# A change to a kernel

A Trainium2 kernel in raw Bass. Each change is traced through the code before it is run; then its result is given, and at the end why.

## The inputs

From the reference program:

~~~python
D_MODEL = 2048
BATCH = 1
SEQ = 512
DEPTH = 1
DEC_BATCH = 8
DEC_SEQ = 8
PAST_LEN = 4096
PAGE_SIZE = 128
CONV_DIM = D_MODEL
CONV_WIDTH = 3
GLA_HEADS = 4
GLA_DK_TOT = D_MODEL // 2
GLA_DV_TOT = D_MODEL
GLA_DK = GLA_DK_TOT // GLA_HEADS
GLA_DV = GLA_DV_TOT // GLA_HEADS
GLA_RANK = 16
GLA_TAU = 16.0
GLA_CHUNK = 64
NORM_EPS = 1e-6
SPLITS = (D_MODEL, D_MODEL, CONV_DIM, CONV_DIM, CONV_DIM, CONV_DIM,
          GLA_DK_TOT, GLA_DK_TOT, GLA_DV_TOT, GLA_DV_TOT, GLA_RANK)
IN_WIDTH = 2 * D_MODEL + 4 * CONV_DIM + 2 * GLA_DK_TOT + 2 * GLA_DV_TOT + GLA_RANK
kernel_name = "hybrid_shortconv_gla_step"
_drawn_inputs = setup_inputs
def setup_inputs(seed: int = 0) -> dict:
    key = jax.random.key(seed)
    ks = jax.random.split(key, 16)
    f32 = jnp.float32
    x_prompt = jax.random.normal(ks[0], (BATCH, SEQ, D_MODEL), f32)
    x_sample = jax.random.normal(ks[1], (DEC_BATCH, DEC_SEQ, D_MODEL), f32)
    state_conv = jax.random.normal(ks[2], (DEPTH, DEC_BATCH, CONV_WIDTH - 1, CONV_DIM), f32)
    state_gla = 0.5 * jax.random.normal(ks[3], (DEPTH, DEC_BATCH, GLA_HEADS, GLA_DK, GLA_DV), f32)
    norm_g = 1.0 + 0.02 * jax.random.normal(ks[4], (DEPTH, D_MODEL), f32)
    w_in = jax.random.normal(ks[5], (DEPTH, D_MODEL, IN_WIDTH), f32) * D_MODEL ** -0.5
    conv_w = jax.random.normal(ks[6], (DEPTH, CONV_WIDTH, CONV_DIM), f32) * CONV_WIDTH ** -0.5
    w_alpha2 = jax.random.normal(ks[7], (DEPTH, GLA_RANK, GLA_DK_TOT), f32) * GLA_RANK ** -0.5
    b_alpha = 0.01 * jax.random.normal(ks[8], (DEPTH, GLA_DK_TOT), f32)
    gla_norm_g = 1.0 + 0.02 * jax.random.normal(ks[9], (DEPTH, GLA_DV), f32)
    w_branch_a = jax.random.normal(ks[10], (DEPTH, CONV_DIM, D_MODEL), f32) * CONV_DIM ** -0.5
    w_branch_b = jax.random.normal(ks[11], (DEPTH, GLA_DV_TOT, D_MODEL), f32) * GLA_DV_TOT ** -0.5
    w_out = jax.random.normal(ks[12], (DEPTH, D_MODEL, D_MODEL), f32) * D_MODEL ** -0.5
    final_norm_g = 1.0 + 0.02 * jax.random.normal(ks[13], (D_MODEL,), f32)
    return {"x_prompt": x_prompt, "x_sample": x_sample, "state_conv": state_conv,
            "state_gla": state_gla, "norm_g": norm_g, "w_in": w_in, "conv_w": conv_w,
            "w_alpha2": w_alpha2, "b_alpha": b_alpha, "gla_norm_g": gla_norm_g,
            "w_branch_a": w_branch_a, "w_branch_b": w_branch_b, "w_out": w_out,
            "final_norm_g": final_norm_g}
def setup_inputs(seed=0):
    import zlib
    import numpy as np
    out = dict(_drawn_inputs(seed))
    spreads = {}
    factors = {'b_alpha': 8.0, 'gla_norm_g': 8.0, 'final_norm_g': 2.773}
    for name, (base, spread) in spreads.items():
        noise = np.random.default_rng([zlib.crc32(name.encode()), seed]).standard_normal(out[name].shape)
        drawn = base * np.exp(spread * noise) if base else spread * noise
        out[name] = __import__('jax').numpy.asarray(drawn.astype(out[name].dtype))
    for name, factor in factors.items():
        out[name] = (out[name] * factor).astype(out[name].dtype)
    return out
~~~

## The kernel

This version passes the check below. Parts that the changes do not touch are left out, as marked.

~~~python
from contextlib import ExitStack
import concourse.bass as bass
from concourse import mybir
ALU = mybir.AluOpType
ACT = mybir.ActivationFunctionType
AX_X = mybir.AxisListType.X
F32 = mybir.dt.float32
F32R = mybir.dt.float32r
U8 = mybir.dt.uint8
P = 128
EPS = 1e-6
TAU = 16.0
# ... lines 13 to 58 left out
def hybrid_kernel(nc, x_prompt, x_sample, state_conv, state_gla, norm_g, w_in, conv_w, w_alpha2,
# ... lines 60 to 62 left out
    D = x_prompt.shape[2]
    TP = x_prompt.shape[1]
    NS, LS = x_sample.shape[0], x_sample.shape[1]
    TS = NS * LS
    T = TP + TS
    H, DK, DV = state_gla.shape[2:]
    RANK = w_alpha2.shape[1]
    KT = D // P
    NT = TP // P
    KK, VV = DK // P, DV // P
    CH = KT // H
    UNIT = KT * P
    LR_LO = 32
    G_S = TP // 2
    KH = KT // 2
    SCALED_BY_DVE, SCALED_BY_ACT = (3, 0, 1), (4, 2)
    HALF = T // 2
    LAST = T - P
    S0 = P - TS
    NB = NT + NS
    assert (KT, NT, KK, VV, CH, TS, RANK) == (16, 4, 2, 4, 4, 64, 16)
    c_ga, c_gb, c_cb, c_cc, c_cx, c_cg = (n * D for n in range(6))
    c_q = 6 * D
    c_k = c_q + H * DK
    c_v = c_k + H * DK
    c_gg = c_v + H * DV
    c_lr = c_gg + H * DV
    w_in_k = w_in[0].rearrange("(k p) c -> p k c", p=P)
    w_in_h = w_in[0].rearrange("(h k p) c -> h p k c", h=2, p=P)
    w_a_h = w_branch_a[0].rearrange("(h k p) c -> h p k c", h=2, p=P)
    w_b_h = w_branch_b[0].rearrange("(h k p) c -> h p k c", h=2, p=P)
    w_o_h = w_out[0].rearrange("(k h p) c -> h p k c", h=2, p=P)
    xs_rows = x_sample.rearrange("s t d -> (s t) d")
    ys_rows = y_sample.rearrange("s t d -> (s t) d")
    zt_d = nc.dram_tensor("zt_d", [2, NPROD, P, KH, HALF], F32, kind="Internal").ap()
    zs_d = nc.dram_tensor("zs_d", [2, len(AHEAD[1]), 2, P, KH, HALF], F32, kind="Internal").ap()
    o_d = nc.dram_tensor("o_d", [KT, P, T], F32, kind="Internal").ap()
    c_d = nc.dram_tensor("c_d", [P, KT * 2 * NS + 64], F32, kind="Internal").ap()
    gate_d = nc.dram_tensor("gate_d", [2, KT, P, T], F32, kind="Internal").ap()
    ma_d = nc.dram_tensor("ma_d", [KT, P, T], F32, kind="Internal").ap()
    zw_d = nc.dram_tensor("zw_d", [len(WAY) - 1, P, KH, HALF], F32, kind="Internal").ap()
    zp_d = nc.dram_tensor("zp_d", [len(SPLIT_WAY), 2, P, KH, HALF], F32, kind="Internal").ap()
    rows_d = nc.dram_tensor("rows_d", [AWAY, P, (NT + 1) * 2 * P], F32, kind="Internal").ap()
    ctx = ExitStack()
    with ctx:
        arena_bytes = nc.sbuf_usable_end - nc.sbuf_base - 64
        arena_bytes -= arena_bytes % 32
        base = (nc.sbuf_base + 31) // 32 * 32
        ctx.enter_context(nc.sbuf_tensor("arena", [P, arena_bytes // 4], F32))
        size = {F32: 4, F32R: 4, U8: 1}
        cursor = {"at": base}
        def put(name, shape, dt):
            t = nc.alloc_sbuf_tensor_at(name, shape, dt, offset=cursor["at"])
            n = size[dt]
            for s in shape[1:]:
                n *= s
            cursor["at"] += (n + 31) // 32 * 32
            return t
        w_at = cursor["at"]
# ... lines 122 to 127 stand in the diff
            return nc.alloc_sbuf_tensor_at(name, [P, HU], dt, offset=at)
        piece_of = {"a11": [piece("pa11_0", raw_at[1]), piece("pa11_1", hi_at[1] + HU * 4)],
                    "a22": [piece("pa22_0", raw_at[1] + HU * 4), piece("pa22_1", raw_at[0] + HU * 4)],
                    "a21": [piece("pa21", hi_at[1])] * 2,
                    "a12": [piece("pa12", raw_at[0])] * 2}
        ring_at = [lo_at[1], hi_at[0], lo_at[0]]
        ring_hi = [piece(f"ring_hi{n}", ring_at[n], F32R) for n in range(RING)]
        ring_lo = [piece(f"ring_lo{n}", ring_at[n] + HU * 4, F32R) for n in range(RING)]
        ident = put("ident", [P, P], F32)
        gate_at = cursor["at"]
        gate_tile = put("gate_tile", [P, 2, T], F32)
        state_3 = nc.alloc_sbuf_tensor_at("state_3", [P, KK, DV], F32, offset=gate_at)
        assert KK * DV <= 2 * T
        conv_state = nc.alloc_sbuf_tensor_at("conv_state", [P, KT, 2 * NS], F32, offset=gate_at)
        mix_at = cursor["at"]
        mix_tile = put("mix_tile", [P, 2, T], F32)
        u_row = nc.alloc_sbuf_tensor_at("u_row", [P, 2, TP + 2], F32, offset=mix_at)
        stat = put("stat", [P, 64], F32)
        eps = put("eps", [P, 1], F32)
        v2_at = cursor["at"]
        v2 = put("v2", [P, 2, DV], F32R)
        q_state = nc.alloc_sbuf_tensor_at("q_state", [P, DV], F32, offset=v2_at)
        nsq = put("nsq", [P, P], F32)
        pair = put("pair", [P, TS], F32)
        e5, v_2, v_3, e1 = (nc.alloc_sbuf_tensor_at(f"part{n}", [P, HALF], F32, offset=v2_at + n * HALF * 4)
                            for n in range(4))
        assert v2_at + 4 * HALF * 4 <= cursor["at"]
        square_c = nc.alloc_sbuf_tensor_at("square_c", [P, 3 * P], F32, offset=v2_at)
        parts = put("parts", [P, (PAIRS_O + 1) * (NT + 1)], F32)
        y_at = cursor["at"]
        act_y = put("act_y", [P, KT, 2, T], F32R)
        y_end = cursor["at"]
        y_f32 = nc.alloc_sbuf_tensor_at("y_f32", [P, KT, 2, T], F32, offset=y_at)
        g_at = cursor["at"]
        act_x = put("act_x", [P, 4, 2, KH, HALF], F32R)
        x_f32 = nc.alloc_sbuf_tensor_at("x_f32", [P, 4, 2, KH, HALF], F32, offset=g_at)
        QUARTER = 2 * KH * HALF * 4
        arena_end = base + arena_bytes
        assert cursor["at"] <= arena_end, cursor["at"] - arena_end
        OUT_N = (NT + 1) * 2 * P
        out_rows = nc.alloc_sbuf_tensor_at("out_rows", [P, PLACES, OUT_N + 2 * P], F32, offset=g_at + 2 * QUARTER)
        back_y = nc.alloc_sbuf_tensor_at("back_y", [P, PLACES, NT + 1, T], F32,
                                         offset=y_at + (KH * 2 * T + HALF) * 4)
        back_x = nc.alloc_sbuf_tensor_at("back_x", [P, AWAY - PLACES, NT + 1, 2 * P], F32,
                                         offset=g_at + 3 * QUARTER)
        assert PLACES * (OUT_N + 2 * P) * 4 <= QUARTER and SLOTS[3][0:2] == ("y22", 3)
        gate_r = nc.alloc_sbuf_tensor_at("gate_r", [P, 2, T], F32R, offset=gate_at)
        mix_r = nc.alloc_sbuf_tensor_at("mix_r", [P, 2, T], F32R, offset=mix_at)
        cursor["at"] = g_at
        x_rows = put("x_rows", [P, NT + 1, D], F32)
        vec_rows = put("vec_rows", [P, P], F32)
        conv_rows = put("conv_rows", [2 * NS, D], F32)
        g_rows = put("g_rows", [P, D], F32)
        staging_end = cursor["at"]
        cursor["at"] = g_at
        cum = put("cum", [P, KK, T], F32)
# ... lines 184 to 187 left out
        LR_END = LR_ROWS[-1] + RANK
        lr_at = cursor["at"]
        lr_t = put("lr_t", [P, T], F32)
        lr_r = nc.alloc_sbuf_tensor_at("lr_r", [P, T], F32R, offset=lr_at)
# ... lines 192 to 203 left out
        sq_s = nc.alloc_sbuf_tensor_at("sq_s", [P, VV * TS], F32, offset=kd_one_at)
# ... lines 205 to 218 left out
        u_smp = nc.alloc_sbuf_tensor_at("u_smp", [P, 2, NS, LS + 2], F32, offset=g_at + 4 * QUARTER)
        assert g_at + 4 * QUARTER + 2 * NS * (LS + 2) * 4 <= arena_end
        square_b = nc.alloc_sbuf_tensor_at("square_b", [P, 2 * P], F32, offset=g_at + 4 * QUARTER)
# ... lines 222 to 226 left out
        sum_4, state_c = spare(3)[:, 0, :], spare(3)[:, 1, 0:KT * 2 * NS]
        tail_c, vec_c = spare(5)[:, 0, 0:KT * (2 * NS + 2)], spare(5)[:, 1, 0:64]
# ... lines 229 to 236 left out
        cbal, cconv, cgla = 0, 8, 8 + 3 * KT
        NVEC = cgla + VV
        G4 = 4
        NXT = (NT + 1) * (KT // G4)
# ... lines 241 to 247 left out
        raw_in = [sem(f"raw_in{n}") for n in range(2)]
        zeroed = sem("zeroed")
        hi_ready, lo_ready, code_done = sem("hi_ready"), sem("lo_ready"), sem("code_done")
# ... lines 251 to 326 left out
        def load_unit(sp, u, src, par):
            if u >= 2:
                wait_turn(sp, lo_ready, u - 1 + START)
            k, c = src.shape[1], src.shape[2]
            sp.dma_start(raw[par][:, :].rearrange("p (k c) -> p k c", k=k), src).then_inc(raw_in[par], 16)
        def round_hi(act, u, par, turns):
            act.wait_ge(raw_in[par], 16 * turns)
            if u == 2:
                act.wait_ge(code_done, 1)
            elif u > 2:
                act.wait_ge(half_done, 2 * (u - 2))
            nc.scalar.activation(w_hi[par][:, :], raw[par][:, :], ACT.Copy).then_inc(hi_ready, 1)
        def subtract_lo(dve, u, par):
            dve.wait_ge(hi_ready, u + 1)
            nc.vector.tensor_tensor(w_lo[par][:, :], raw[par][:, :], w_hi[par][:, :].bitcast(F32),
# ... lines 342 to 376 left out
            return (c21_act, sum(by_act[:u + 1])) if by_act[u] else (c21_dve, u + 1 - sum(by_act[:u + 1]))
        closing = [u < PAIR_A and FIRST[u][0] in ("g", "o") for u in range(NPAIR)]
        def closed_before(u):
            return sum(closing[:u])
        def gates_before(u, par):
            return sum(FIRST[v][0] in ("ga", "gb") for v in range(par, u, 2))
        def z_tile(u):
            kind, m = FIRST[u]
            return mix[(m + 1) % 2] if kind == "o" else gate_tile
        def product_at(g):
            return LAST_ORDER[g % NPROD] if g >= NG - NPROD else g % NPROD
        def end_of(u, p):
            return NPROD * u + (LAST_ORDER.index(p) if u == NPAIR - 1 else p) + 1
        def source_of(g):
            return "a11" if g >= NG - NPROD and product_at(g) == 5 else SOURCE[product_at(g)]
        def sums_before(g):
            return 4 * (g // NPROD) + (0, 1, 2, 2, 3, 4, 4)[product_at(g)]
        mix = [gate_tile, mix_tile]
        GATES_A = 16 * (PAIRS_B + 1)
        def raw_slice(p, k):
            return slot_of(SLOTS[3][p], 1, True)[:, k, :]
        def way(n):
            return y_f32[:, KH + n, 0, HALF:T]
        def made_at(m, p):
            if p == 0 or m == PAIRS_B - 1:
                return raw_slice(p, m)
            if p in WAY:
                return way(WAY[p])
            return mix_tile[:, 0, HALF:T]
        def high_at(p):
            return gate_r[:, 0, HALF:T] if p == 4 else gate_r[:, 1, 0:HALF]
        def low_at(p):
            return mix_r[:, 0, HALF:T] if p == 4 else mix_r[:, 1, 0:HALF]
        def c_split(order, p):
            return 4 + 2 * NPROD + MADE + max(n for n, c in enumerate(order) if c[1] == p) + 1
        def landed(p):
            return 16 * (2 + 2 * (p in AHEAD[0]) + 1 + (p in SPLIT_WAY or p == 1))
        def place(m):
            return (m + 1) % PLACES
        def rows_of(m, tiles, n0=0, n1=2):
            ap = out_rows[:, place(m), 0:OUT_N].rearrange("p (t c) -> p t c", c=2 * P)
            return ap[:, tiles[0]:tiles[-1] + 1, n0 * P:n1 * P]
        def parts_of_row(t):
            return ((0, back_y[:, :, t, 0:2 * P]), (PLACES * 2 * P, back_x[:, :, t, :]),
                    (AWAY * 2 * P, out_rows[:, :, t * 2 * P:(t + 1) * 2 * P]))
        def store_rows(eng, t, scaled, before, done):
            r0 = S0 if t == NT else 0
            to = ys_rows if t == NT else y_prompt[0, t * P:(t + 1) * P, :]
            for n, (c, part) in enumerate(parts_of_row(t)):
                eng.wait_ge(scaled, 3 * before + n + 1)
                w = part.shape[1] * 2 * P
                eng.dma_start(to[:, c:c + w].rearrange("t (q c) -> t q c", c=2 * P), part[r0:P]).then_inc(done, 16)
        @block.sync
        def _(sp):
            sp.dma_start(ident[:, :], const_f32[:, 0:P]).then_inc(ident_in, 16)
            sp.dma_start(g_rows[0:1, :], norm_g[0:1, :]).then_inc(g_in, 16)
            sp.dma_start(x_rows[:, 0, :], x_prompt[0, 0:P, :]).then_inc(x_in[0], 16)
# ... lines 434 to 440 stand in the diff
            def unit_src(u):
                i, s = divmod(u - U_BODY, NSTEP)
                if i == H:
                    return w_in_k[:, :, c_ga + s * P:c_ga + (s + 1) * P]
                n = s - STEPS.index(STEPS[s])
                c = {"k": c_k + i * DK, "q": c_q + i * DK, "v": c_v + i * DV}[STEPS[s]] + n * P
                return w_in_k[:, :, c:c + P]
            for u in range(U_BODY, U_O):
                load_unit(sp, u, unit_src(u), u % 2)
            def load_piece(u, name):
                half = (name in ("a12", "a22")) * 1
                c = tiles_of(u)[name in ("a21", "a22")] * P
                if u < PAIR_A:
                    c += {"c": c_cc, "x": c_cx, "b": c_cb, "g": c_cg, "o": c_gg, "ga": c_ga, "gb": c_gb}[FIRST[u][0]]
                    src = w_in_h[half][:, :, c:c + P]
                else:
                    src = (w_a_h, w_b_h, w_o_h)[phase_of(u) - 1][half][:, :, c:c + P]
                sp.dma_start(piece_of[name][u % 2][:, :].rearrange("p (k c) -> p k c", k=KH), src
                             ).then_inc(piece_in[name][u % 2], 16)
            def load_operand(f, p):
                slot = SLOTS[f + 1][p]
                if f == 2:
                    if p in SPLIT_WAY:
                        sp.wait_ge((t3_out, t2_out)[SPLIT_WAY.index(p)], 32 * (PAIRS_B - 1))
                        for b in range(2):
                            sp.dma_start(slot_of(slot, b).bitcast(F32)[:, 0:KH - 1, :],
                                         zp_d[SPLIT_WAY.index(p), b][:, 0:KH - 1, :]).then_inc(blk_in[p], 16)
                    else:
                        for k0, k1 in ((0, KH - 2), (KH - 2, KH - 1)) if p == 1 else ((0, KH - 1),):
                            sp.wait_ge(way_out, 32 * k1)
                            sp.dma_start(slot_of(slot, 1, True)[:, k0:k1, :],
                                         zw_d[WAY[p] - KH // 2][:, k0:k1, :]).then_inc(blk_in[p], 16)
                elif p in AHEAD[f]:
                    for b in range(2):
                        sp.dma_start(slot_of(slot, b).bitcast(F32), zs_d[f, AHEAD[f].index(p), b]).then_inc(blk_in[p], 16)
                else:
                    sp.dma_start(slot_of(slot, 1, True),
                                 zt_d[f, STORED.index(PRODUCTS[p].split()[1])]).then_inc(blk_in[p], 16)
            def load_operands(u, p0, p1):
                for p in range(p0, p1):
                    sp.wait_ge(prod_done, NPROD * (u - 1) + p)
                    load_operand(phase_of(u) - 1, p)
            for u in range(NPAIR):
                if u + 1 in (PAIR_A, PAIR_B):
                    sp.wait_ge(ahead_out, 32 * aheads(phase_of(u)))
                    load_operand(phase_of(u), 0)
                if u == 0:
                    sp.wait_ge(lo_ready, U_O - 1 + START)
                elif u == 1:
                    sp.wait_ge(half_done, NH - 2)
                else:
                    sp.wait_ge(part_lo, NPROD * (u - 2) + 6)
                load_piece(u, "a11")
                if u - 1 in (PAIR_A, PAIR_B, PAIR_C):
                    load_operands(u - 1, 4, NPROD)
                if u == 1:
                    sp.wait_ge(lo_ready, U_O + START)
                elif u > 1:
                    sp.wait_ge(part_lo, NPROD * (u - 2) + 7)
                load_piece(u, "a22")
                if u in (PAIR_A, PAIR_B):
                    load_operands(u, 1, 3)
                if u == PAIR_C:
                    load_operands(u, 1, 2)
                if u == 0:
                    sp.wait_ge(half_done, NH - 2)
                else:
                    sp.wait_ge(part_lo, NPROD * (u - 1) + 5)
                load_piece(u, "a21")
                if u == 0:
                    sp.wait_ge(lo_ready, U_O + START)
                else:
                    sp.wait_ge(part_lo, NPROD * (u - 1) + 6)
                load_piece(u, "a12")
                if u in (PAIR_A, PAIR_B, PAIR_C):
                    load_operands(u, 2 if u == PAIR_C else 3, 4)
            for t in SCALED_BY_DVE:
                store_rows(sp, t, y_dve, SCALED_BY_DVE.index(t), y_out_sp)
# ... lines 519 to 525 stand in the diff
            pool.dma_start(vec_rows[cgla:cgla + VV, :],
                           gla_norm_g[0].rearrange("(k p) -> k p", p=P)).then_inc(const_in, 16)
            pool.dma_start(conv_rows[:, :], state_conv[0].rearrange("s r d -> (s r) d")).then_inc(const_in, 16)
            for g in range(2):
                w = TS // 2
                for r in range(0, P, w):
                    pool.dma_start(seq_sel[r:r + w, g * (NS // 2):(g + 1) * (NS // 2)],
                                   const_f32[S0 + g * w:S0 + (g + 1) * w,
                                             P + T + g * (NS // 2):P + T + (g + 1) * (NS // 2)]).then_inc(const_in, 16)
            pool.dma_start(mask_stage, const_f32[:, P + T + NS:P + T + NS + NLEVEL * P]).then_inc(const_in, 16)
            pool.wait_ge(const_in, 16 * 13)
            pool.wait_ge(xt_done, NXT)
            def load_w2(i):
                for r0 in LR_ROWS:
                    pool.dma_start(w2_rows[r0:r0 + RANK, :], w_alpha2[0, :, i * DK:(i + 1) * DK]).then_inc(w2_in, 16)
            nc.gpsimd.memset(w2_rows[:, :], 0.0).then_inc(zeroed, 1)
            pool.wait_ge(zeroed, 2)
            pool.dma_start(reset[:, :], const_f32[:, P:P + T]).then_inc(reset_in, 16)
            load_w2(0)
            pool.wait_ge(cst_ready, 1)
            pool.dma_start(c_d[:, 0:KT * 2 * NS], conv_state[:, :, :].rearrange("p k r -> p (k r)")).then_inc(c_out, 16)
            pool.dma_start(c_d[:, KT * 2 * NS:], cvec[:, :]).then_inc(c_out, 16)
            def load_state(i, j):
                rows = state_gla[0, j, i, :, :].rearrange("(k p) v -> k p v", p=P)
                if NS * i + j >= SLOTS_S:
                    pool.wait_ge(st_out[j % SLOTS_S], KK * 16 * (NS // SLOTS_S * i + j // SLOTS_S))
                for kk in range(KK):
                    pool.dma_start(state_of(j)[:, kk, :], rows[kk]).then_inc(st_in[j // 2 % 2], 16)
            for j in range(SLOTS_S - 1):
                load_state(0, j)
            pool.wait_ge(c_out, 32)
            load_state(0, SLOTS_S - 1)
            for h in range(NH):
                i = head_at(h, 2)
                if i is not None and i + 1 < H:
                    pool.wait_ge(logits, i + 1)
                    load_w2(i + 1)
                i = head_at(h, 12)
                if i:
                    for j in range(SLOTS_S):
                        load_state(i, j)
                i, j = bit_at(h - 2, AT_SEQ)
                if i is not None:
                    rows = new_gla_sample[0, j, i, :, :].rearrange("(k p) v -> k p v", p=P)
                    for kk in range(KK):
                        pool.wait_ge(seq_upd, (i * NS + j) * KK + kk + 1)
                        pool.dma_start(rows[kk], state_of(j)[:, kk, :]).then_inc(st_out[j % SLOTS_S], 16)
                    if j + SLOTS_S < NS:
                        load_state(i, j + SLOTS_S)
                i = head_at(h, AT_CHUNK[NT - 1] + 2)
                if i is not None:
                    pool.wait_ge(chunk_state, (i + 1) * NT)
                    pool.dma_start(new_gla_prompt[0, 0, i, :, :].rearrange("(k p) v -> p k v", p=P),
                                   s_prompt[:, :, :]).then_inc(sp_out, 16)
                i, c = mean_at(h - 2)
                if i is not None:
                    w = P if c < NT else TS
# ... lines 583 to 636 left out
            pool.dma_start(state_c, c_d[:, 0:KT * 2 * NS]).then_inc(c_in, 16)
            pool.dma_start(vec_c, c_d[:, KT * 2 * NS:]).then_inc(c_in, 16)
# ... lines 639 to 755 left out
            first = 0 if turned else B
            return tokens.rearrange("p (c n) -> p c n", n=2 * B)[:, :, first:first + B]
        def of_both(tile, l, keys, ref=False):
            B = LEVELS[l]
            at = (0 if keys else MID) + ((B - 1 if keys else B) if ref else 0)
            first = tile[:, at:at + 1]
            return bass.AP(tensor=first.tensor, offset=first.offset,
                           ap=[list(first.ap[0]), [2 * B, MID // (2 * B)],
                               [(MID + 1 if ref else MID + B) if keys else -(MID + 1) if ref else B - MID, 2],
                               [0 if ref else 1, B]])
        def one_before(tile):
            first = tile[:, MID + 1:MID + 2]
            return bass.AP(tensor=first.tensor, offset=first.offset,
                           ap=[list(first.ap[0]), [2, MID // 2], [-(MID + 1), 2], [1, 1]])
        def blocks_of(tile, l, keys):
            B = LEVELS[l]
            return tile[:, 0 if keys else MID:MID if keys else TP].rearrange("p (c h n) -> p c h n", h=2, n=B)
        def row_blocks(g):
            W = TS // 2
            return [slice(r, r + W) for r in (S0 + g * W, g * W, P - (g + 1) * W, (1 - g) * W)]
        def prompt_blocks(t, n):
            return t[:, :, 0:TP].rearrange("p k (c n) -> p k c n", n=n)
        def sample_blocks(t, n):
            return t[:, :, TP:T].rearrange("p k (c n) -> p k c n", n=n)
        def lr_parts(h):
            first = bank[:, 2:4, :].rearrange("p b (q h t) -> p (b q) h t", q=2, h=2)
            w = P + TS
            return first[:, 0:NT - 1, h, :], bank[:, 0, h * w:(h + 1) * w]
        def lr_halves():
            return lr_t[:, 0:TP - P].rearrange("p (c t) -> p c t", c=NT - 1), lr_t[:, TP - P:T]
        def turned_group(t, g, n):
            if t == NT and g == 2:
                return bank[:, 0, 0:G4 * n]
            return acc[g // 2][:, g % 2 * 512:g % 2 * 512 + G4 * n]
        @block.scalar
        def _(act):
            A = nc.scalar.activation
            def row_squares(t):
                n = P if t < NT else TS
                act.wait_ge(x_in[t], 16)
                if t:
                    act.wait_ge(sq_done, t)
                A(w_lo[1][0:n, :], x_rows[0:n, t, :], ACT.Square,
                  accum_out=stat[0:n, t:t + 1]).then_inc(sq_done, 1)
            def row_roots(first, last):
                act.wait_ge(sq_done, last + 1)
                A(stat[:, 16 + first:17 + last], stat[:, first:last + 1], ACT.Sqrt, bias=eps[:, :], scale=1.0 / D
                  ).then_inc(rms_in, 1)
            def row_root(t):
                row_squares(t)
                if t < NT - 1:
                    row_roots(t, t)
                if t == NT:
                    row_roots(NT - 1, NT)
            act.wait_ge(eps_set, 1)
            A(stat[:, 40:41], eps[:, :], ACT.Sqrt)
            row_root(0)
# ... lines 813 to 819 stand in the diff
                    round_hi(act, 1, 1, 1)
                n = P if t < NT else TS
                for g in range(KT // G4):
                    act.wait_ge(xt_done, t * (KT // G4) + g + 1)
                    A(act_y[:, g * G4:(g + 1) * G4, 0, t * P:t * P + n],
                      turned_group(t, g, n).rearrange("p (k t) -> p k t", k=G4), ACT.Copy).then_inc(h_hi, 1)
            act.wait_ge(code_done, 1)
            A(lr_halves()[0], lr_parts(0)[0], ACT.Copy)
            A(lr_halves()[1], lr_parts(0)[1], ACT.Copy).then_inc(lr_saved, 1)
            def split_hi(g):
                u, p = g // NPROD, product_at(g)
                src = source_of(g)
                if p in (0, 3, 6):
                    act.wait_ge(piece_in[src][u % 2], 16 * (u // PER_BUF[src] + 1))
                else:
                    act.wait_ge(w_sum, sums_before(g))
                if g >= RING:
                    act.wait_ge(prod_done, g - RING + 1)
                A(ring_hi[g % RING][:, :], piece_of[src][u % 2][:, :], ACT.Copy).then_inc(part_hi, 1)
            def save_half(v):
                (i, n), j = divmod(v // 2, NSTEP), v % 2
                cols = slice(j * HALF, (j + 1) * HALF)
                act.wait_ge(half_done, v + 1)
                src = half_bank[v % 2][:, 0:HALF]
                if i == H:
                    if j == 0:
                        if n:
                            act.wait_ge(extra_out, 16 * n)
                        else:
                            act.wait_ge(v_turned, VV * H)
                    A(mix_tile[:, 1, cols], src, ACT.Sigmoid).then_inc(half_saved, 1)
                elif n < 4:
                    if i and n + j == 0:
                        act.wait_ge(gram_done, NLEVEL * i)
                    for of, to in half_parts(j):
                        if n < 2:
                            ins = A(qk[:, 1, n, to], src[:, of], ACT.Copy)
                        else:
                            ins = A(qk[:, 0, n - 2, to], src[:, of], ACT.Copy, scale=DK ** -0.5)
                    ins.then_inc(half_saved, 1)
                else:
                    m = n - 4
                    if m < 2:
                        act.wait_ge(kd_turned, 2 * i + 2)
                    else:
                        act.wait_ge(v_turned, VV * i + m - 1)
                    for of, to in half_parts(j):
                        ins = A(mix_tile[:, m % 2, to], src[:, of], ACT.Copy)
                    ins.then_inc(half_saved, 1)
            def chunk_outputs(i, c):
                act.wait_ge(chunk_mm, i * NCH + c + 1)
                ap = b_out.rearrange("p (v t) -> p v t", v=VV)
                if c >= PAIRED:
                    ap = ap[:, :, ::-1]
                if c:
                    act.wait_ge(ssq_ready, i * NCH + c)
# ... lines 876 to 880 left out
                A(o_c[:, c % 2, :, :], ap, ACT.Copy).then_inc(chunk_sq, 1)
# ... lines 882 to 887 left out
            def save_kd(i, n):
# ... lines 889 to 891 left out
                A(kd_rows[:, 2 * n:2 * n + 2, :], b_out, ACT.Copy).then_inc(kd_saved, 1)
            def save_keys(i):
# ... lines 894 to 896 left out
                A(kd_seq[:, :, :], b_keys.rearrange("p (g d) -> p g d", g=2), ACT.Copy).then_inc(key_hi, 1)
            def save_v(i, m):
# ... lines 899 to 902 left out
                A(v_rows[:, :, m * P:(m + 1) * P], two[:, 0:NCH * P].rearrange("p (t c) -> p t c", c=P), ACT.Copy
                  ).then_inc(v_saved, 1)
            def seq_values(i):
# ... lines 906 to 908 left out
                for g in range(2):
                    own, under, _, _ = row_blocks(g)
                    A(v2[own, g, :], v_rows[own, NT, :], ACT.Copy)
                    ins = A(v2[under, g, :], v_rows[own, NT, :], ACT.Copy)
                ins.then_inc(v2_hi, 1)
            def mask_keys(i, j):
# ... lines 915 to 919 left out
                A(kd_one[:, :], kd_seq[:, j // (NS // 2), :].bitcast(F32), ACT.Copy, scale=seq_sel[:, j:j + 1]
# ... lines 921 to 956 left out
            for h in range(NH):
# ... lines 958 to 969 left out
                if i is not None:
                    act.wait_ge(seq_mm, i * NS + NS)
                    A(q_state[:, :], b_smp, ACT.Copy).then_inc(inter_saved, 1)
# ... lines 973 to 999 left out
                if h % 2 == 0 and h + 2 < NH:
                    u = h // 2 + 2
                    round_hi(act, u, u % 2, u // 2 + 1)
                if h == NH - 2:
                    split_hi(0)
                if h - NH in (-6, -5, -2, -1):
                    q = {-6: 0, -5: 1, -2: 2, -1: 3}[h - NH]
                    act.wait_ge(x_raw, q + 1)
                    A(act_x[:, q, 1, :, :], x_f32[:, q, 0, :, :], ACT.Copy).then_inc(x_hi, 1)
# ... lines 1009 to 1011 left out
            def save(u, b, dst, p):
                act.wait_ge(prod_done, end_of(u, p))
                A(dst[:, :], psum_of(u)[b], ACT.Copy).then_inc(part_saved, 1)
# ... lines 1015 to 1031 left out
            def save_tails(r):
# ... lines 1033 to 1035 left out
                for b in range(4):
                    ins = A(tail_rows[b], acc[1][0:2 * NS + 2, b * 2 * P:(b + 1) * 2 * P], ACT.Copy)
                ins.then_inc(tail_saved, 1)
            def slice_hi(u, p):
                m = u - PAIR_B
                act.wait_ge(c_made, 2 * m + (1 if p == 4 else 2))
                A(high_at(p), made_at(m, p), ACT.Copy).then_inc(t_hi, 1)
            def rest_hi(n):
# ... lines 1044 to 1056 left out
                A(slot_of(SLOTS[3][p], 0)[:, k0:k1, :], src, ACT.Copy).then_inc(x_hi, 1)
# ... lines 1058 to 1066 left out
            def save_c21(u):
                act.wait_ge(prod_done, NPROD * u + NPROD)
                act.wait_ge(c11_read, u + 1)
                A(mix[u % 2][:, 1, 0:HALF], psum_of(u)[1], ACT.Copy, scale=-1.0).then_inc(c21_act, 1)
            for u in range(NPAIR):
                kind = kind_of(u)
                last = kind_of(u - 1) if u else "branch"
                for p in range(NPROD):
# ... lines 1075 to 1093 left out
                    if p == 0 and last == "c":
                        act.wait_ge(prod_done, NPROD * u)
                        A(c_tile[1][:, 0, :], psum_of(u - 1)[1], ACT.Copy).then_inc(c21_act, 1)
# ... lines 1097 to 1114 left out
                    for h, start in ((1, PAIR_A), (2, PAIR_B)):
                        q = SPLITS[h - 1].get(g - (start - 1) * NPROD)
                        if q is not None:
# ... lines 1118 to 1122 left out
                            A(slot_of(slot, 0), slot_of(slot, 1, True), ACT.Copy).then_inc(x_hi, 1)
                    m = u - PAIR_B
                    if 0 <= m < MADE and p == 5:
                        act.wait_ge(c11_read, u + 1)
                        A(slot_of(SLOTS[3][0], 0)[:, m, :], made_at(m, 0), ACT.Copy).then_inc(x_hi, 1)
                    if 0 < m < PAIRS_B and p == 0:
                        slice_hi(u - 1, 4)
                    if 0 < m < PAIRS_B and p == 1:
                        slice_hi(u - 1, 2)
                    for n, c in enumerate(C_HI):
                        if g - (PAIR_C - 1) * NPROD == c[0]:
                            rest_hi(n)
                    if u == PAIR_C and p == 2:
                        A(stat[:, 40:41], eps[:, :], ACT.Sqrt)
                    if u > PAIR_C and p == (5 if u < NPAIR - 1 else 4):
                        act.wait_ge(out_sum, 2 * (u - PAIR_C))
                        squares(u - 1 - PAIR_C, range(NT + 1), 0, 2, u - 1 - PAIR_C, u - 1 - PAIR_C)
            def root_out(tiles, count):
                act.wait_ge(mean_sq, count)
                A(stat[:, 16 + tiles[0]:16 + tiles[-1] + 1], stat[:, 8 + tiles[0]:8 + tiles[-1] + 1], ACT.Sqrt
                  ).then_inc(rms_out, 1)
            def scale_row(t, count):
                act.wait_ge(y_rstd, count)
                act.wait_ge(weighted, PAIRS_O - 1 + count)
                if count == 1:
                    act.wait_ge(back_in, 16 * AWAY)
                for n, (_, part) in enumerate(parts_of_row(t)):
                    if n == 1 and count == 1:
                        save_c21(NPAIR - 1)
                    A(part, part, ACT.Copy, scale=stat[:, 24 + t:25 + t]).then_inc(y_act, 1)
            L = PAIRS_O - 1
            act.wait_ge(out_sum, 2 * L + 1)
            squares(L, EARLY, 0, 2, L, L)
            root_out(EARLY, 1)
            scale_row(SCALED_BY_ACT[0], 1)
            act.wait_ge(out_sum, 2 * L + 2)
            squares(L, LATE, 0, 1, L, L + 1)
            root_out(LATE, 2)
            scale_row(SCALED_BY_ACT[1], 2)
        @block.tensor
        def _(pe):
            pe.wait_ge(ident_in, 16)
            def forget_code(t):
                n = P if t < NT - 1 else P + TS
                out = bank[:, 2 + t // 2, t % 2 * 256:t % 2 * 256 + 2 * n] if t < NT - 1 else bank[:, 0, 0:2 * n]
                for k in range(KT):
                    mm = nc.tensor.matmul(out, w_hi[0][:, k * P:(k + 1) * P],
                                          act_y[:, k, :, t * P:t * P + n], start=(k == 0), stop=(k == KT - 1))
                return mm
            def stay_warm(n):
                for _ in range(n):
                    nc.tensor.transpose(bank[:, 0, 0:P], ident[:, :], ident[:, :])
            def turn_constants():
                pe.wait_ge(const_in, 16 * 13)
                nc.tensor.transpose(bank[:, 1, 256:256 + NVEC], vec_rows[0:NVEC, :], ident[0:NVEC, 0:NVEC])
                for k in range(KT):
                    tr = nc.tensor.transpose(bank[:, 1, k * 2 * NS:(k + 1) * 2 * NS], conv_rows[:, k * P:(k + 1) * P],
                                             ident[0:2 * NS, 0:2 * NS])
                tr.then_inc(cst_t, 1)
            pe.wait_ge(g_in, 16)
            pe.wait_ge(mean_set, 1)
            for b in range(4):
# ... lines 1185 to 1191 stand in the diff
                stay_warm(WARM[t])
                pe.wait_ge(x_scaled, t + 1)
                for g in range(KT // G4):
                    if t:
                        pe.wait_ge(h_lo, (t - 1) * (KT // G4) + g + 1)
                    for k in range(G4):
                        tr = nc.tensor.transpose(turned_group(t, g, n)[:, k * n:(k + 1) * n],
                                                 x_rows[0:n, t, (g * G4 + k) * P:(g * G4 + k + 1) * P],
                                                 ident[0:n, 0:n])
                    tr.then_inc(xt_done, 1)
                if t == 1:
# ... lines 1203 to 1209 stand in the diff
                pe.wait_ge(lr_split, 1)
                if i:
                    pe.wait_ge(lvl_merged, NLEVEL * i)
                    pe.wait_ge(kd_saved, 2 * i)
                    if i > 1:
                        pe.wait_ge(inter_saved, i - 1)
                        pe.wait_ge(ssq_ready, NCH * (i - 1))
                for kk in range(KK):
                    w = w2_r[:, kk * P:(kk + 1) * P]
                    nc.tensor.matmul((b_smp, b_out)[kk], w, lr_r[0:LR_END, 0:TP], start=True, stop=True)
                    mm = nc.tensor.matmul(b_gram[:, kk * TS:(kk + 1) * TS], w, lr_r[0:LR_END, TP:T],
                                          start=True, stop=True)
                mm.then_inc(logits, 1)
            def turn_kd(i, n):
                if n == 0:
                    pe.wait_ge(kd_ready, i + 1)
                    if i:
                        pe.wait_ge(chunk_sq, NT * i)
                        pe.wait_ge(chunk_state, NT * i)
                else:
                    pe.wait_ge(kd_saved, 2 * i + n)
                for c in range(2):
                    t0 = (n * 2 + c) * P
                    for kk in range(KK):
                        o = (c * KK + kk) * P
                        tr = nc.tensor.transpose(b_out[:, o:o + P], mix_tile[:, kk, t0:t0 + P], ident[:, :])
                        if n == 0:
                            tr = nc.tensor.transpose(b_keys[:, o:o + P], dec[:, kk, c * P:(c + 1) * P], ident[:, :])
                tr.then_inc(kd_turned, 1)
            def turn_v(i, m):
                pe.wait_ge(half_saved, NHALF * i + 2 * m + 10)
                if m:
                    pe.wait_ge(v_saved, i * VV + m)
                elif i:
                    pe.wait_ge(seq_upd, NS * i * KK)
                two = bank[:, 0:2, :].rearrange("p b c -> p (b c)")
                for c in range(NCH):
                    t0 = c * P if c < NT else LAST
                    tr = nc.tensor.transpose(two[:, c * P:(c + 1) * P], mix_tile[:, m % 2, t0:t0 + P], ident[:, :])
                tr.then_inc(v_turned, 1)
            def level(i, l):
                if l:
                    pe.wait_ge(lvl_merged, i * NLEVEL + l)
                elif i:
                    pe.wait_ge(chunk_state, NT * i)
                if l == len(LEVELS) - 1:
                    pe.wait_ge(lvl_ready, i * NLEVEL + l + 1)
                    nc.tensor.matmul(b_gram[:, 0:G_S + TS // 2], mean_w[:, :], dec[:, 0, MID:TP + TS // 2],
                                     start=True, stop=True).then_inc(gram_done, 1)
                    return
                if l < len(LEVELS):
                    pe.wait_ge(lvl_ready, i * NLEVEL + l + 1)
                    for a in range(PAIRED):
                        for kk in range(KK):
                            mm = nc.tensor.matmul(b_gram[:, a * P:(a + 1) * P], dec[:, kk, a * P:(a + 1) * P],
                                                  dec[:, kk, MID + a * P:MID + (a + 1) * P],
# ... lines 1266 to 1342 left out
            for h in range(NH):
# ... lines 1344 to 1347 left out
                else:
                    pe.wait_ge(h_lo, (NT - 1) * (KT // G4) + 3 if h == 0 else NXT)
# ... lines 1350 to 1352 left out
                if h == 0:
                    pe.wait_ge(hi_ready, u + 1)
# ... lines 1355 to 1357 left out
                order = [(k, n) for k in range(KT) for n in range(len(PASSES))]
                if h == 0:
                    order = sorted(order, key=lambda kn: PASSES[kn[1]][0])
                for k, n in order:
# ... lines 1362 to 1369 left out
                    mm = nc.tensor.matmul(half_bank[h % 2][:, 0:HALF], (w_hi, w_lo)[a][par][:, k * P:(k + 1) * P],
                                          y_of(k, b, j), start=(k == 0 and n == 0), stop=(k == KT - 1 and n == 2))
# ... lines 1372 to 1512 left out
        def _(dve):
# ... lines 1514 to 1558 left out
            for t in range(NT + 1):
                if t == 1:
                    dve.wait_ge(hi_ready, 1)
                    lr_w = w_hi[0][:, :].rearrange("p (k c) -> p k c", k=KT)
                    V.tensor_tensor(lr_w[:, :, LR_LO:LR_LO + RANK],
                                    raw[0][:, :].rearrange("p (k c) -> p k c", k=KT)[:, :, 0:RANK],
                                    lr_w[:, :, 0:RANK].bitcast(F32), ALU.subtract).then_inc(lo_ready, 1)
# ... lines 1566 to 1568 left out
                for g in range(KT // G4):
                    dve.wait_ge(h_hi, t * (KT // G4) + g + 1)
# ... lines 1571 to 1578 left out
            V.tensor_copy(conv_state[:, :, :].rearrange("p k r -> p (k r)"), bank[:, 1, 0:KT * 2 * NS]
# ... lines 1580 to 1584 left out
            code = slice(0, RANK)
            low, high = (slice(r, r + RANK) for r in LR_ROWS[2:])
# ... lines 1587 to 1976 left out
            def conv_y(u, n, prompt):
                y = gate_tile[:, n, 0:TP] if prompt else samples(gate_tile[:, n, TP:T])
                t = FIRST[u][1] + n * KH
                w = [vec_c[:, cconv + r * KT + t:cconv + r * KT + t + 1] for r in range(3)]
# ... lines 1981 to 2346 left out
~~~

## The check

Each version is built for the chip and then run in the instruction-level simulator with its race detector on. The run must end, and the outputs must be finite and agree with the reference within bounds. A version can fail by a data race, a semaphore race, a deadlock, NaN or inf, wrong values, a read of memory that it has not written, or a refusal by the build. The simulator fills memory that was never written with NaN and refuses most reads of bytes that still belong to an earlier tile.

## Change 1, to the kernel above

~~~diff
--- before.py
+++ after.py
@@ -122,6 +122,7 @@
         raw = [put(f"raw{n}", [P, UNIT], F32) for n in range(2)]
         w_hi = [put(f"w_hi{n}", [P, UNIT], F32R) for n in range(2)]
         w_lo = [put(f"w_lo{n}", [P, UNIT], F32R) for n in range(2)]
+        w_code = nc.alloc_sbuf_tensor_at("w_code", [P, UNIT], F32, offset=w_at + 2 * UNIT * 4)
         raw_at, hi_at, lo_at = ([w_at + (2 * q + n) * UNIT * 4 for n in range(2)] for q in range(3))
         HU = KH * P
         def piece(name, at, dt=F32):
@@ -434,7 +435,6 @@
             for t in range(1, NT):
                 sp.dma_start(x_rows[:, t, :], x_prompt[0, t * P:(t + 1) * P, :]).then_inc(x_in[t], 16)
                 if t == 2:
-                    sp.wait_ge(zeroed, 1)
                     sp.dma_start(raw[0][:, :].rearrange("p (k c) -> p k c", k=KT)[:, :, 0:RANK],
                                  w_in_k[:, :, c_lr:c_lr + RANK]).then_inc(raw_in[0], 16)
             sp.dma_start(x_rows[0:TS, NT, :], xs_rows).then_inc(x_in[NT], 16)
@@ -519,7 +519,7 @@
             sp.wait_ge(y_out_sp, 16 * 3 * len(SCALED_BY_DVE))
         @block.gpsimd
         def _(pool):
-            nc.gpsimd.memset(raw[0][:, :], 0.0).then_inc(zeroed, 1)
+            nc.gpsimd.memset(w_code[:, :], 0.0).then_inc(zeroed, 1)
             pool.dma_start(vec_rows[cbal:cbal + 8, :], b_alpha[0].rearrange("(k p) -> k p", p=P)).then_inc(const_in, 16)
             pool.dma_start(vec_rows[cconv:cconv + 3 * KT, :],
                            conv_w[0].rearrange("j (k p) -> (j k) p", p=P)).then_inc(const_in, 16)
@@ -813,7 +813,10 @@
             row_root(1)
             for t in range(NT + 1):
                 if t == 1:
-                    round_hi(act, 0, 0, 1)
+                    act.wait_ge(raw_in[0], 16)
+                    act.wait_ge(zeroed, 1)
+                    A(w_hi[0][:, :].rearrange("p (k c) -> p k c", k=KT)[:, :, 0:RANK],
+                      raw[0][:, :].rearrange("p (k c) -> p k c", k=KT)[:, :, 0:RANK], ACT.Copy).then_inc(hi_ready, 1)
                 if t + 2 <= NT:
                     row_root(t + 2)
                 if t == NT - 1:
@@ -1185,7 +1188,7 @@
                 nc.tensor.matmul(bank[:, b, :], mean_w[0:1, :], g_rows[0:1, b * 512:(b + 1) * 512], start=True, stop=True
                                  ).then_inc(g_spread, 1)
             pe.wait_ge(g_set, 4)
-            WARM = (10, 8, 8, 8, 0)
+            WARM = (10, 8, 0, 8, 0)
             CODE_AT = 4
             for t in range(NT + 1):
                 n = P if t < NT else TS
@@ -1203,7 +1206,7 @@
                     pe.wait_ge(lo_ready, 1 + START)
                 if 0 < t < NT:
                     forget_code(t - 1)
-                if t == NT - 1:
+                if t == 1:
                     turn_constants()
             def logits_of(i):
                 pe.wait_ge(w2_split, i + 1)
~~~

### Trace

1. The diff, hunk by hunk.
 - A new name `w_code`, [P, UNIT] F32, at `w_at + 2 * UNIT * 4`.
 - SP: `sp.wait_ge(zeroed, 1)` before the `raw[0]` code load is removed.
 - Pool: the first memset writes `w_code` instead of `raw[0]`; it still increments `zeroed`.
 - ACT at t == 1: `round_hi(act, 0, 0, 1)` becomes waits on `raw_in[0]` and `zeroed`, then a Copy of columns 0:RANK of each k block into `w_hi[0]`, incrementing `hi_ready`.
 - PE: `WARM[2]` goes from 8 to 0.
 - PE: `turn_constants()` moves from t == 3 to t == 1; it touches bank 1, `const_in`, `cst_t`, `vec_rows`, `conv_rows`.

2. Where is `w_code`? UNIT = 16 * 128 = 2048 elements, 8192 bytes per partition. `put` lays down raw0 at w_at, raw1 at +8192, w_hi0 at +16384. The offset 2 * 2048 * 4 = 16384 gives exactly `w_hi[0]`, of the same extent. All sizes are multiples of 32, so no padding shifts it, and `hi_at[0]` (q = 1, n = 0) is the same number. `alloc_sbuf_tensor_at` leaves `cursor` alone, so no space is used.

3. Are all bytes that PE reads written? `forget_code` reads `w_hi[0][:, k * P:(k + 1) * P]`, all 128 columns for k = 0..15. Columns 0:16 come from the new ACT copy. Columns 32:48 come from the DVE subtract into `lr_w[:, :, LR_LO:LR_LO + RANK]`. Columns 16:32 and 48:128 come from the Pool memset. For k = 0, k = 7 and k = 15 the rearranged block starts at 0, 896 and 1920, and each is covered alike. The old code rounded a zero-filled `raw[0]` to zeros there, so the values are the same.

4. Is the memset ordered before the partial writes and before PE? Pool memset completion raises `zeroed` to 1; ACT has `act.wait_ge(zeroed, 1)` before its copy. The copy raises `hi_ready` to 1; DVE has `dve.wait_ge(hi_ready, 1)` and then raises `lo_ready`; PE has `pe.wait_ge(lo_ready, 1 + START)` before the first `forget_code`. Each increment rides on the producing instruction. The chain Pool, ACT, DVE, PE therefore covers the columns that only Pool wrote. The value of START is left out, but neither it nor any `lo_ready` increment is touched by the diff.

5. Could an earlier user of `w_hi[0]` meet the memset, which now runs at the kernel start? ACT's scratch in `row_squares` is `w_lo[1]`, at w_at + 5 * 8192, hence disjoint. The ring alias over `hi_at[0]` first comes in after `split_hi(0)` with h == NH - 2. The DVE preamble and the place of `mask_stage` are left out; the printed lines show no user there.

6. Does anything still need zeros in `raw[0]`? The loads write `[:, :, 0:RANK]` for each k. ACT now reads only `[:, :, 0:RANK]`, and DVE reads `raw[0]...[:, :, 0:RANK]`. The next printed reader of the whole tile is `round_hi` for u = 2, with par 0 and turns 2, so it waits `raw_in[0]` >= 32, after `load_unit(2)` has filled the tile. The question of a NaN from unwritten columns ends with that wait. The SP load needs no order against Pool, since Pool no longer writes `raw[0]`.

7. Semaphore counts. `raw_in[0]`: the code load makes 16 and ACT waits 16. The next increment is from unit 2, whose load waits `lo_ready` past the code unit, which follows the ACT copy through `hi_ready`. `hi_ready` still gets one increment from the code unit, so `subtract_lo`'s `u + 1` is unchanged. `zeroed`: 1 from `w_code`, 2 from `w2_rows`. Can ACT's wait for 1 be met by the second increment? The second memset sits behind `pool.wait_ge(xt_done, NXT)`. Reaching NXT = 20 needs PE's t = 4 transposes, which wait `h_lo` of t = 3, which need `h_hi` from ACT after its t = 1 copy. The second increment is thus ordered after ACT's wait.

8. Is the new ACT instruction legal? Both views are [128, 16, 16] with partition step one row, SBUF to SBUF, F32 in and F32R out, as `round_hi` had over the whole tile. The Pool memset is to SBUF in F32, and zero has the same bits in either dtype. F32 names over F32R bytes feed matmuls elsewhere too: `load_operand` fills `slot_of(slot, b).bitcast(F32)` by DMA. No printed builder rule speaks against the memset, though whether a builder check follows aliases is not shown.

9. `turn_constants` at t == 1: can its wait deadlock? It needs `const_in` >= 16 * 13. Pool issues b_alpha, conv_w, gla_norm_g and state_conv (4), then seq_sel with g of 2 and r = 0, 32, 64, 96 (8), then mask_stage (1), which makes 13. None of those stands behind a wait: the first Pool waits are `const_in` itself and `xt_done`, both after the thirteenth start. So PE at t = 1 waits on nothing that waits on PE. `pe.wait_ge(lo_ready, ...)` at t = 1 needs ACT's copy, which needs `raw_in[0]` (SP, now with no wait) and `zeroed` (Pool's first instruction); that too has no cycle.

10. Bank 1 in the longer window. Transposes write columns 0:256 (16 * 16) and 256:316 (NVEC = 8 + 48 + 4 = 60), inside 512. Earlier use: `g_spread` matmuls write banks 0 to 3, and their readers are closed by `pe.wait_ge(g_set, 4)`. From t = 1 to t = 4, `stay_warm` writes bank 0; `forget_code(0)` and `forget_code(1)` write bank 2, and `forget_code(2)` bank 3; `turned_group` writes `acc` or bank 0. Nothing printed overwrites bank 1 before DVE copies `bank[:, 1, 0:KT * 2 * NS]` after its loop.

11. Does bank 1 meet another engine while PE writes it? A collision, by the Trainium skill's PSUM page, is two engines on one bank and quadrant at once. ACT and DVE at t = 1 to 4 work on `turned_group` in `acc` or bank 0. The bank 1 copies to `conv_state` stand after the loop; their wait is left out with `cst_t` unchanged, and an earlier `cst_t` increment can only make it easier to meet. There is still exactly one call and one increment.

12. Interleaving with accumulation: `forget_code(0)` ends with `stop` at k = 15 before the transposes start, and it is in bank 2. A transpose in bank 1 clears bits only in its own bank, per the Trainium skill's PSUM page, so groups in banks 0, 2 and 3 keep theirs.

13. `WARM[2] = 0`: `range(0)` issues nothing. The dropped transposes of `ident` wrote scratch in bank 0 and carried no increment, so no count changes.

14. Weighing. The riskiest new access is PE's read of the `w_hi[0]` columns that only Pool's memset writes; `act.wait_ge(zeroed, 1)` and the hi_ready/lo_ready chain close it. The moved transposes are closed by `g_set` and by bank 1 being otherwise idle. What remains is unseen: DVE preamble scratch and a builder view of F32R producers. The forecast is a pass.

Verdict before the run: it passes the check (chance of passing: 88 in 100).

### Result

The version read memory that it had not written, or went out of bounds.

~~~text
RuntimeError: Attempt to read data for sbuf tensor w_hi0_51 (id: 9) accessed memory that's potentially conflicting with
  - w_code_55 (line 125, 
~~~

## Trying a fix

The message says that a read through `w_hi0` met bytes that still belong to `w_code`; line 125 is where `w_code` is declared, and the rest is cut. Both names start at `w_at + 16384`. Pool's memset writes all 2048 columns as `w_code`. ACT then claims columns 0:16 of each 128-column block as `w_hi[0]`, and DVE 32:48. Columns 16:32 and 48:128 stay with `w_code`, while `forget_code(0)` reads the whole block as `w_hi[0]`: likely the refused read. Ordering is not at fault. The new name and its memset set this off. A repair must write the zeros under the reader's name. A bitcast view of `w_hi[0]` does so with no extra copy, as `load_operand` does for `slot_of(slot, b).bitcast(F32)`. `w_code` has no other printed use.

~~~diff
--- before.py
+++ after.py
@@ -123,5 +123,4 @@
         w_hi = [put(f"w_hi{n}", [P, UNIT], F32R) for n in range(2)]
         w_lo = [put(f"w_lo{n}", [P, UNIT], F32R) for n in range(2)]
-        w_code = nc.alloc_sbuf_tensor_at("w_code", [P, UNIT], F32, offset=w_at + 2 * UNIT * 4)
         raw_at, hi_at, lo_at = ([w_at + (2 * q + n) * UNIT * 4 for n in range(2)] for q in range(3))
         HU = KH * P
@@ -520,5 +519,5 @@
         @block.gpsimd
         def _(pool):
-            nc.gpsimd.memset(w_code[:, :], 0.0).then_inc(zeroed, 1)
+            nc.gpsimd.memset(w_hi[0][:, :].bitcast(F32), 0.0).then_inc(zeroed, 1)
             pool.dma_start(vec_rows[cbal:cbal + 8, :], b_alpha[0].rearrange("(k p) -> k p", p=P)).then_inc(const_in, 16)
             pool.dma_start(vec_rows[cconv:cconv + 3 * KT, :],
~~~

Every byte that `forget_code` reads is now written under `w_hi[0]`, in the same place and order, so no count or space total moves. The chain from `zeroed` through `hi_ready` to `lo_ready` still orders the memset. The new risk is a build check that wants each producer of an F32R matmul operand to write F32R; the DMA through a bitcast in `load_operand` is only partial evidence against it. A pass is likely. Chance of passing: 80 in 100.

The patched version passed the check.

The pass confirms that the foreign name was the fault and that the build accepts the bitcast memset; it does not confirm which read was refused, and the patched version was not run on a chip. The patch only quiets the check: engine, bytes, address and waits stay the same. It gives up nothing of the change but the name, and no other printed place needs mending.

## Why change 1 failed

The rule that decides is the stated check: the simulator refuses most reads of "bytes that still belong to an earlier tile", and a second tensor allocated over the same bytes becomes their owner when it is written. Before the change, Pool zeroed `raw[0]` under its own name, and `round_hi` wrote the whole of `w_hi[0]` under its own.

Only the checker objects. By the code, the zeros reach the same addresses and the chain `zeroed`, `hi_ready`, `lo_ready` orders them before PE. The failing version was not run on a chip.

The trace in hindsight. Step 3 stopped too early. Its count of the columns by address is right ("Columns 16:32 and 48:128 come from the Pool memset"), but it never asked under which name they were written. Step 2 had the proof of the alias: offset 16384 "gives exactly `w_hi[0]`".

Step 8 noticed the question, "whether a builder check follows aliases is not shown", but put it to the builder and not to the simulator, whose rule was printed. Its comparison also fails: `slot_of(slot, b).bitcast(F32)` is a view of one tensor, not a second allocation. Step 14 named PE's read of these columns as the riskiest access and called it closed by the semaphore chain, which settles order and not ownership; it left open only "DVE preamble scratch and a builder view of F32R producers".

Step 9 is too broad in "PE at t = 1 waits on nothing that waits on PE": ACT reaches its copy at t = 1 only after its waits on `xt_done` for t = 0. Those increments come from earlier PE transposes, so there is still no cycle.

The counts of 13 for `const_in` and 20 for NXT hold on recount. Step 6 rightly cleared the unwritten columns of `raw[0]`, and the patched version keeps that partial load and copy.

To carry over. When a change initialises a buffer through a second tensor allocated at the same offset, list for each later read the bytes last written under the other name; after partial overwrites most reads of the rest are refused by this simulator, while a `bitcast` view of the one tensor passed.
